# A change to a kernel

A Trainium2 kernel in Tile. Each change is traced through the code before it is run; then its result is given, and at the end why.

## The inputs

From the reference program:

~~~python
D_MODEL = 1024
BATCH = 1
SEQ = 128
DEPTH = 2
DEC_BATCH = 1
DEC_SEQ = 1024
PAST_LEN = 256
GRID_W = 64
N_EVEN = (DEPTH + 1) // 2
N_ODD = DEPTH // 2
DA_HEADS = 4
DA_QK = 64
DA_V = 2 * DA_QK
DA_WIDTH = DA_HEADS * DA_V
S5_WIDTH = D_MODEL - DA_WIDTH
S5_CH = 16
S5_GROUPS = S5_WIDTH // S5_CH
S5_STATE = 64
IN_WIDTH = 3 * DA_WIDTH + S5_WIDTH
POOL_WINDOWS = (2, 4, 8, 16)
POOL_GROUPS = len(POOL_WINDOWS)
POOL_CH = D_MODEL // POOL_GROUPS
FF_HIDDEN = 4 * D_MODEL
N_MOD = 6
ROPE_BASE = 10000.0
Q_BLOCK = 128
EPS = 1e-6
kernel_name = 'hybrid_diffattn_s5_pool_diffusion_step'
~~~

The reference program's inputs, by name, type and shape:

~~~text
x_prompt: float32 [1, 128, 1024]
x_sample: float32 [1, 1024, 1024]
cache_k: float32 [1, 1, 256, 4, 128]
cache_v: float32 [1, 1, 256, 4, 128]
state_s5: float32 [1, 1, 2, 32, 64, 2]
c: float32 [1, 1024]
c_ctx: float32 [1024]
mod_w: float32 [2, 1024, 6144]
mod_b: float32 [2, 6144]
norm_g: float32 [2, 2, 1024]
mix_w_in: float32 [1, 1024, 2048]
mix_w_out: float32 [1, 1024, 1024]
diff_lambda_qk: float32 [1, 4, 64]
diff_subln_g: float32 [1, 128]
s5_lambda_re: float32 [1, 2, 32, 64]
s5_lambda_im: float32 [1, 2, 32, 64]
s5_log_dt: float32 [1, 2, 32]
s5_b_re: float32 [1, 2, 32, 64, 16]
s5_b_im: float32 [1, 2, 32, 64, 16]
s5_c_re: float32 [1, 2, 32, 16, 64]
s5_c_im: float32 [1, 2, 32, 16, 64]
s5_d: float32 [1, 512]
s5_w_glu: float32 [1, 512, 512]
pool_w: float32 [1, 4, 256, 256]
pool_scale: float32 [1, 1024]
ff_w1: float32 [2, 1024, 4096]
ff_w2: float32 [2, 4096, 1024]
final_norm_g: float32 [1024]
~~~

## The kernel

This version passes the check below. Parts that the changes do not touch are left out, as marked.

~~~python
import math
import numpy as np
import concourse.bass as bass
import concourse.tile as tile
from concourse import mybir
from concourse.masks import make_identity
F32 = mybir.dt.float32
F32R = mybir.dt.float32r
I32 = mybir.dt.int32
AF = mybir.ActivationFunctionType
ALU = mybir.AluOpType
AX = mybir.AxisListType
PSUM = bass.MemoryType.PSUM
DRAM = bass.MemoryType.DRAM
D = 1024
KT = 8
TL, TX = 1024, 128
NTOK = TL + TX
NB = 3
BN = 384
BX = BN + 2
HEADS = 4
PAST = 256
KEYS = TL + PAST
G = 32
C8 = 8
NCL, NCX = TL // C8, TX // C8
CX0 = NCL + 2
UC = CX0 + NCX
NPS = 3 * G + 256 + 2 * KT
SLOTS = UC + 1
BBN = 512 + 4 * UC
FF = 4096
NFF = FF // 128
EPS = 1e-6
RB = 3
CV = 5
SC = lambda n: (0, 0) if n < 4 else (2, 2)
PIN = "TPVSA"
PINA = "T"
L0 = (3,)
MI = 4
CMB = "A"
SO = 1
FP = (range(8), range(8), ())
TS = 4
T0 = 1
TABV = (0,)
SH1 = 3
YV = (0,)
GF = (True, True)
SQV = ()
SQP = ()
LS = 4
NS = 22
KH = (0, 3)
KN = {5: 0, 32: 3}
NP = 2
NQ = 0
MODT = (0, 1, 2, 3, 4, 5, 10, 11)
MODV = ((24, 40),)
TB = 3
MB = 2
LAM_INIT = 0.8 - 0.6 * math.exp(-0.3 * 0)
WINDOWS = (2, 4, 8, 16)
MAGIC = 12582912.0
SEGS = [[(0, BN, 0)], [(0, BN, 0)], [(0, 256, 0), (256, BN, 1)]]
def build(nc, tc, a, o, probe=None):
    pinned = set()
    class Engine:
        def __init__(self, name, e):
            self.name, self.e = name, e
        def __getattr__(self, op):
            f = getattr(self.e, op)
            def call(*args, **kw):
                ins = f(*args, **kw)
                if self.name in pinned:
                    tc.keep_in_program_order(ins)
                return ins
            return call
    V, A, T, P, S_ = (Engine(n, e) for n, e in (("V", nc.vector), ("A", nc.scalar), ("T", nc.tensor),
# ... lines 82 to 84 left out
    def pr(name, ap):
        if probe is not None:
            probe(nc, name, ap)
    class Pool:
        def __init__(self, name, side=None, space=None, waits="tile"):
            kw = dict(name=name, bufs=1)
            if waits is not None:
                kw["reuse_waits"] = waits
            if space is not None:
                kw["space"] = space
            if side is not None:
                kw["side"] = side
            self.cm = tc.tile_pool(**kw)
            self.p = self.cm.__enter__()
        def __call__(self, shape, dt, name, bufs=1, tag=None):
            return self.p.tile(shape, dt, name=name, tag=tag or name, bufs=bufs)
        def close(self):
            self.cm.__exit__(None, None, None)
    def tt(e, out, x, y, op):
        return e.tensor_tensor(out, x, y, op=op)
    def stt(e, out, x, s, y, op0, op1):
        e.scalar_tensor_tensor(out, x, s, y, op0=op0, op1=op1)
# ... lines 107 to 115 left out
    K = Pool("consts", side="left")
    ident = K([128, 128], F32, "ident")
    make_identity(nc, ident)
    ones32 = K([128, 32], F32, "ones32")
    V.memset(ones32, 1.0)
    selbc = K([128, 128], F32, "selbc")
# ... lines 122 to 127 left out
    def part(n, pat=None, **kw):
        v = pk_[0][:, off[0]:off[0] + n]
        off[0] += n
        return v.rearrange(pat, **kw) if pat else v
# ... lines 132 to 141 left out
    modc = [K([128, 48, 2], F32, f"modc{l}") for l in range(2)]
    avec = [K([128, KT, 2], F32, f"avec{i}") for i in range(4)]
    gps = K([128, KT, 2], F32, "gps")
    W = Pool("W", side="left")
    turns = [0]
    def raw_tile(shape, dt=F32):
        turns[0] = (turns[0] + 1) % 3
        return W(shape, dt, "raw", bufs=2) if turns[0] else W(shape, dt, "raw1")
    WA = [Pool("WA", side="left")]
    WB = [2]
    GB = [2]
    YB = [3]
    H = Pool("H", side="left")
    UR = Pool("u", side="left")
    ar8, ai8, ar16, ai16 = (UR([128, 2, G], F32, nm) for nm in ("ar8", "ai8", "ar16", "ai16"))
    def u_tile():
        return UR([128, C8, UC], F32, "U", bufs=4)
    pmm = Pool("pmm", side="left", space=PSUM)
    psn = Pool("psn", side="left", space=PSUM)
    def bcast(ap, shape):
        return ap.to_broadcast(shape)
    def table_set(name):
        return nc.scalar.preload_act_table_set(name)
    table_set("silu_and_others")
    IT = Pool("inT", side="right")
    inT = IT([128, G, 2, 128], F32, "inT")
    S = Pool("s5p", side="right")
# ... lines 169 to 177 left out
    V.memset(csil[:, :, 2:32], 0.0)
    ms_tile = lambda: S([128, 512], F32, "ms", bufs=2)
    def mod_steps(layer, n, rawp=None, resp=None):
        gp = lambda shape, nm: psn(shape, F32, nm, bufs=GB[0], tag="g")
        pm = []
        raws = {}
        def load(k2):
            raws[k2] = (rawp or (lambda: raw_tile([128, 2, 512])))()
            dma(raws[k2], a["mod_w"][MODT.index(n), k2])
        def quarter(k2):
            if k2 == 0:
                pm.append(gp([128, 512], "pm"))
            if k2 not in raws:
                load(k2)
            raw = raws[k2]
            for j in range(2):
                k = 2 * k2 + j
                g = k % 4
                T.matmul(pm[0][32 * g:32 * g + 32], csil[:, k], raw[:, j], start=k < 4, stop=k >= 4,
                         tile_position=(0, 32 * g))
            if k2 == 3:
                pm.append(ms_tile())
                last_ms[0] = A.activation(pm[1], pm[0], AF.Copy)
        def result():
            ms = pm[1]
            p2 = resp() if resp else gp([128, 4, 2], "p2")
            for j in range(4):
                last_p2[0] = T.matmul(p2[:, j], ms[:, 128 * j:128 * j + 128], sel2, start=True, stop=True)
            tt(V, modc[layer][:, 4 * n:4 * n + 4], p2,
               modb[:, layer, 4 * n:4 * n + 4, None].to_broadcast([128, 4, 2]), ALU.add)
        return [lambda k2=k2: quarter(k2) for k2 in range(4)] + [result, load]
    def mod_chunk(layer, n, rawp=None):
        for f in mod_steps(layer, n, rawp)[:5]:
            f()
    def scale_vec(i):
        layer, half = divmod(i, 2)
        s = modc[layer][:, (3 * half + 1) * 8:(3 * half + 2) * 8]
        stt(V, avec[i], s, 1.0, ng[:, i, :, None].to_broadcast([128, KT, 2]), ALU.add, ALU.mult)
    last_bc = [None]
    last_p2 = [None]
    last_ms = [None]
    def norm_sums(xb, sq, s4, done=False):
        if not done:
            A.activation(s4, xb[0], AF.Square)
            for k in range(1, KT):
                A.activation(sq(k), xb[k], AF.Square)
                tt(V, s4, s4, sq(k, True), ALU.add)
            pb = psn([128, BN], F32, "npb", bufs=GB[0], tag="g")
            last_bc[0] = T.matmul(pb, selbc, s4, start=True, stop=True)
            return pb
        ps = psn([128, BN], F32, "nps", bufs=GB[0], tag="g")
        for k in range(KT):
            g = k % 4
            T.matmul(ps[32 * g:32 * g + 32], ones32, sq(k, True), start=k < 4, stop=k >= 4, tile_position=(0, 32 * g))
        A.activation(s4, ps, AF.Copy)
        pb = psn([128, BN], F32, "npb", bufs=GB[0], tag="g")
        last_bc[0] = T.matmul(pb, selbc, s4, start=True, stop=True)
        return pb
    def norm_root(pb, y, u):
        A.activation(y, pb, AF.Ln, bias=epsc)
        A.activation(y, y, AF.Exp, scale=-0.5)
        tt(V, u, y, y, ALU.mult)
        stt(V, u, pb, epsc, u, ALU.add, ALU.mult)
        V.tensor_scalar(u, u, -0.5, 1.5, op0=ALU.mult, op1=ALU.add)
        tt(V, y, y, u, ALU.mult)
        return y
    def sq_tile(more=False):
        last = []
        def sq(k, again=False):
            if not again:
                last[:] = [hid([128, BN], F32, ("ph", "pl")[k % 2]) if more else HP([128, BN], F32, "r", bufs=2)]
            return last[0]
        return sq
    def norm_stats(xb, more=False):
        pb = norm_sums(xb, sq_tile(more), HP([128, BN], F32, "s", bufs=2))
        return norm_root(pb, HP([128, BN], F32, "y", bufs=YB[0]), HP([128, BN], F32, "s", bufs=2))
    def gains(i, b, k0, xs, hi, lo):
        for k, (x_, h_, l_) in enumerate(zip(xs, hi, lo), k0):
            for s0, s1, r in SEGS[b]:
                g, xk = avec[i][:, k, r:r + 1], x_[:, s0:s1]
                act = A.activation(h_[:, s0:s1], xk, AF.Copy, scale=g)
                stt(V, l_[:, s0:s1], xk, g, h_[:, s0:s1], ALU.mult, ALU.subtract)
        return act
    def shift_columns(s, hi, lo):
        A.activation(hi[:, :, BN:BX], s, AF.Copy)
        tt(V, lo[:, :, BN:BX], s, hi[:, :, BN:BX], ALU.subtract)
    parts = lambda t: [t[:, k] for k in range(t.shape[1])]
    def weights(src, shape, scale=None, nm="w", nb=None, pool=None):
        return split(load_raw(src, shape), shape, scale, nm, nb, pool)
    def load_raw(src, shape):
        raw = raw_tile(shape)
        dma(raw, src)
        return raw
    def split(raw, shape, scale=None, nm="w", nb=None, pool=None):
        pool, nb = pool or WA[0], nb or WB[0]
        hi = pool(shape, F32R, nm + "h", bufs=nb)
        lo = pool(shape, F32R, nm + "l", bufs=nb)
        if scale is None:
            A.activation(hi, raw, AF.Copy)
            tt(V, lo, raw, hi, ALU.subtract)
        else:
            A.activation(hi, raw, AF.Copy, scale=scale)
            stt(V, lo, raw, scale, hi, ALU.mult, ALU.subtract)
        return hi, lo
    def mm3(p, w, x, nk, order=None):
        n = 0
        for k in order or range(nk):
            for wi, xi in ((0, 0), (0, 1), (1, 0)):
                last = T.matmul(p, w[wi][:, k], x[xi][k], start=n == 0, stop=n == 3 * nk - 1)
                n += 1
        return last
    hb, wu, ys = [], [], []
    xh = [H([128, 2, BX if 6 < i < 11 else BN], F32, f"x{i}") for i in range(12)]
    xs = [[xh[i][:, k, :BN] for i in range(4 * b, 4 * b + 4) for k in range(2)] for b in range(NB)]
    nraw = [0]
    def rawx():
        nraw[0] += 1
        if nraw[0] % (RB + MB) < MB:
            t = S([128, C8, UC], F32, "mraw", tag="usm", bufs=2)
            return t.rearrange("p s c -> p (s c)")[:, :1024].rearrange("p (j n) -> p j n", j=2)
        return raw_tile([128, 2, 512])
    def load_x(b, q):
        for i in range(4 * b, 4 * b + 4):
            q(xh[i][:, :, :BN], a["x"][b][:, 2 * (i % 4):2 * (i % 4) + 2])
    scratch = lambda: u_tile().rearrange("p s c -> p (s c)")[:, :BN]
    sqs = {}
    def squares_x(b, ks):
        if b not in sqs:
            sqs[b] = H([128, KT, BX if b else BN], F32, f"sq{b}", tag=f"hi{min(b + 1, 2)}")[:, :, :BN]
        for k in ks:
            if (b, k) in SQV:
                tt(V, sqs[b][:, k], xs[b][k], xs[b][k], ALU.mult)
            elif (b, k) in SQP:
                tt(P, sqs[b][:, k], xs[b][k], xs[b][k], ALU.mult)
            else:
                A.activation(sqs[b][:, k], xs[b][k], AF.Square)
    def sums(b):
        return norm_sums(xs[b], lambda k, again=False: sqs[b][:, k], scratch(), True)
    def root(b, pb):
        ys.append(norm_root(pb, H([128, BN], F32, f"y{b}"), scratch()))
    def split_x(b):
        hi, lo = H([128, KT, BX if b == 2 else BN], F32R, f"hi{b}"), []
        if b == 0:
            squares_x(b, range(2 * LS))
        for n in range(4 * b, 4 * b + 4):
            k = 2 * (n % 4)
            if b == 0 and k + 2 * LS < KT:
                squares_x(b, (k + 2 * LS, k + 2 * LS + 1))
            l_ = H([128, 2, BX if b == 2 else BN], F32R, f"lo{n}", tag=f"x{n - 1 if n else 12}")
            act = gains(0, b, k, xs[b][k:k + 2], parts(hi[:, k:k + 2]), parts(l_))
            if b == 2:
                shift_columns(modc[0][:, k:k + 2], hi[:, k:k + 2], l_)
            lo.extend(parts(l_))
        hb.append((parts(hi), lo))
        return act
    res = lambda: psA([128, 4, 128], F32, "pt", bufs=2)[:, :, :2]
    m2, m3 = mod_steps(0, 2, rawx, res), mod_steps(0, 3, rawx, res)
    for f in m2[:4]:
# ... lines 336 to 344 left out
    wr.append(load_raw(a["w_in"][1], [128, KT, 128]))
    wu.append(split(wr[0], [128, KT, 128]))
    with tc.issue_after(last_ms[0].ins):
        load_x(1, dma2)
    act = split_x(0)
    wu.append(split(wr[1], [128, KT, 128]))
    def expf(y, x, n):
        t = S([128, 36], F32, "ex_t")[:, :n]
# ... lines 353 to 356 left out
        V.tensor_scalar(k, t, 1.4426950408889634, MAGIC, op0=ALU.mult, op1=ALU.add)
# ... lines 358 to 361 left out
        V.tensor_scalar(p, r, cf[7], None, op0=ALU.mult)
        for i in (6, 5, 4, 3, 2, 1):
            stt(V, p, p, cf[i], r, ALU.add, ALU.mult)
        V.tensor_scalar(p, p, 1.0, None, op0=ALU.add)
        V.tensor_scalar(k, k, 127.0 + 8388608.0, None, op0=ALU.add)
        V.tensor_scalar(k.bitcast(I32), k.bitcast(I32), 23, None, op0=ALU.logical_shift_left)
# ... lines 368 to 390 left out
    V.tensor_scalar(kk, kk, MAGIC, None, op0=ALU.add)
# ... lines 392 to 407 left out
    tt(V, pw[:, :, 1], trig, mag[:, None, :].to_broadcast([128, 2, G]), ALU.mult)
    def cmul(e, ore, oim, xr, xi, yr, yi, tmp, neg_im=False):
        tt(e, ore, xr, yr, ALU.mult)
        tt(e, tmp, xi, yi, ALU.mult)
        tt(e, ore, ore, tmp, ALU.subtract)
        tt(e, oim, xr, yi, ALU.mult)
        tt(e, tmp, xi, yr, ALU.mult)
        tt(e, oim, oim, tmp, ALU.add)
# ... lines 416 to 474 left out
    def table(src, pwr, g0, n, x, tmp):
        sh = [128, n, C8, 16]
        q = lambda j: pwr[:, j, :, g0:g0 + n].rearrange("p s g -> p g s")[:, :, :, None].to_broadcast(sh)
        w = lambda j: src[j][:, g0:g0 + n, None, :].to_broadcast(sh)
        return x[:, 0], x[:, 1], tmp.rearrange("p (g s h) -> p g s h", g=n, s=C8), q, w
    def in_table(oc, after):
        g0 = 4 * oc
        xr, xi, tmp, q, w = table((bb[:, 0], bb[:, 1]), pin, g0, 4, S([128, 2, 4, C8, 16], F32, "in_ri", bufs=TB),
# ... lines 483 to 492 left out
    def project(w, b):
        p = pmm([128, BX], F32, "pmm", bufs=4)
        last = mm3(p[:, :BX if b == 2 else BN], w, hb[b], KT)
        if b == 2:
            cf = K([128, 2], F32, "pcf", bufs=2)
            A.activation(cf, p[:, BN:BX], AF.Copy)
            return p[:, :BN], last, cf
        return p[:, :BN], last
    U = [u_tile() for i in range(4)]
# ... lines 502 to 530 left out
    R = Pool("mix", side="left")
    ST = R([128, G, 2, SLOTS], F32, "ST").rearrange("p g r s -> p r g s")
    def carry(e, g0, n, m, t1, t2):
        k = UC // 2
        cur, nxt = ST[:, :, g0:g0 + n, 2 - m:2 - m + 2 * k - 1:2], ST[:, :, g0:g0 + n, 3 - m:3 - m + 2 * k - 1:2]
        sh = [128, 2, n, k]
        tt(e, t1, cur, ar8[:, :, g0:g0 + n, None].to_broadcast(sh), ALU.mult)
        tt(e, t2, cur[:, ::-1], ai8[:, :, g0:g0 + n, None].to_broadcast(sh), ALU.mult)
        tt(e, t1, t1, t2, ALU.add)
        tt(e, nxt, nxt, t1, ALU.add)
    wq = {}
    def proj_load(i):
        if i < 12:
            wq[i] = W([128, KT, 128], F32, "raw1")
            dma(wq[i], a["w_in"][4 + i])
    def proj_split(i):
        if i < 12:
            wq[i] = split(wq[i], [128, KT, 128], scale=0.125 if i % 3 == 0 else None)
# ... lines 549 to 574 left out
    RP = Pool("rope", side="right")
# ... lines 576 to 579 left out
    A.activation(ncim, ncim, AF.Copy, scale=-1.0)
# ... lines 581 to 584 left out
        def products():
            e = V if i in TABV else P
            tt(e, xr, q(0), w(0), ALU.mult)
            tt(e, tmp, q(1), w(1), ALU.mult)
            tt(e, xr, xr, tmp, ALU.add)
            tt(e, xi, q(0), w(1), ALU.mult)
            tt(e, tmp, q(1), w(0), ALU.mult)
            tt(e, xi, xi, tmp, ALU.subtract)
# ... lines 593 to 641 left out
    psn = Pool("psn", side="left", space=PSUM)
    GB[0] = 3
    late = [None]
    def finish(f):
        if late[0]:
            late[0]()
        late[0] = f
    def keys_in(h):
        kk_ = H([128, 2, PAST], F32R, "chl", tag="x11") if h in KH else rp([128, 2, PAST], F32R, "chl")
        raw = kk_.bitcast(F32)[:, 1]
        dma(raw, a["cache_k"][h])
        def last():
            A.activation(kk_[:, 0], raw, AF.Copy)
            tt(V, kk_[:, 1], raw, kk_[:, 0], ALU.subtract)
            dma(kS[h].rearrange("i x m r c -> (x m r) i c")[:, :, TL:KEYS], kk_.bitcast(F32))
        finish(last)
    step = [0]
    def scan(n):
        for _ in range(n):
            if step[0] < NCL // 2:
                scan_step(step[0])
                step[0] += 1
    def unscaled(b, p, cf, z):
        tt(V, z, p, ys[b], ALU.mult)
        scan(SC(n)[0])
        for s0, s1, q in SEGS[b]:
            A.activation(z[:, s0:s1], z[:, s0:s1], AF.Identity, bias=cf[:, q:q + 1])
    def qk_block(h, kind, b, p, cf, mid):
# ... lines 670 to 679 left out
        scan(SC(n)[1])
        def last():
            hl = zz
            if kind == 1 and b == 2:
# ... lines 684 to 698 left out
    def v_block(h, b, p, cf, mid):
# ... lines 700 to 703 left out
        scan(SC(n)[1])
        def last():
            if b == 2:
                dma(o["nv"][h], z[:, 256:384])
            pt = pvt([128, 3, 128], F32, "pvt", bufs=1)
            for j in range(3):
                T.transpose(pt[:, j], z[:, 128 * j:128 * j + 128], ident)
            A.activation(vv, pt, AF.Copy)
            if b < 2:
                dma(vS[h][:, 3 * b:3 * b + 3], vv)
            else:
                dma(vS[h][:, 6:8], vv[:, 0:2])
                dma(vS[h][:, 10:11], vv[:, 2:3])
        finish(last)
    def out_tiles(oc):
        if oc % 2 == 0:
            m = UR([128, BBN], F32, "mE", tag="bb")
            ori = S3([128, 2, 4, 128], F32, "ori", tag="craw")
            return (ori[:, 0], ori[:, 1]), m[:, :512].rearrange("p (g x) -> p g x", g=4), (
                UR([128, 2, 2, UC], F32, "E", tag="pout"), m[:, 512:].rearrange("p (r g c) -> p r g c", r=2, g=2))
        ori = [S3([128, 4, 128], F32, nm, tag="in_ri", bufs=2) for nm in ("orr", "oii")]
        return ori, S3([128, 4, 128], F32, "mt"), [W([128, 2, 2, UC], F32, "E", tag="raw", bufs=2) for _ in range(2)]
    def out_load(oc, ori, mt):
        g0 = 4 * oc
        for r, x in enumerate(ori):
            dma(x, oS[r, g0:g0 + 4].rearrange("g p m -> p g m"))
        dma(mt, mS[g0:g0 + 4].rearrange("g s h x -> (s h) g x"))
    def out_states(oc, g2, E):
        gg = 4 * oc + 2 * g2
        A.activation(E[0:64], ST[0:64, :, gg:gg + 2, 0:UC], AF.Copy)
        A.activation(E[64:128, :, :, 0:NCL], ST[64:128, :, gg:gg + 2, 0:NCL][:, :, :, ::-1], AF.Copy)
        A.activation(E[64:128, :, :, CX0:UC], ST[64:128, :, gg:gg + 2, CX0:UC][:, :, :, ::-1], AF.Copy)
        V.memset(E[64:128, :, :, NCL:CX0], 0.0)
# ... lines 737 to 751 left out
    def load_head(h):
        Q = [HB([128, NTOK], F32R, f"Q{m}", bufs=2) for m in range(2)]
# ... lines 754 to 758 left out
        def rows(t, r0, src):
            for x in range(2):
                dma(t[r0 + 32 * x:r0 + 32 * x + 32].bitcast(F32), src[x])
# ... lines 762 to 775 left out
    def mod_load(j):
        i, j = divmod(j, 4)
        if i < 4:
            if j == 0:
                mods[i] = mod_steps(0, MODT[4 + i], mraw)
            mods[i][5](j)
    def before(n):
# ... lines 783 to 793 left out
        if 0 <= oc < 8:
            out_products(oc, *outs.pop(oc))
    def after(n):
        i, k = divmod(n, 3)
        for m in range(G // 2):
            if tab_at(m) == n:
                tabs[m] = s5_table(m)
                tabs[m][0]()
        oc = n - NS
        if 0 <= oc < 8:
            assert step[0] >= NCL // 2
            ori, mt, E = outs[oc] = out_tiles(oc)
            out_load(oc, ori, mt)
    def post(n):
        oc = n + 1 - NS
        if 0 <= oc < 8:
            assert step[0] >= NCL // 2
            for g2 in range(2):
                carry(V, 4 * oc + 2 * g2, 2, 2, *(RP([128, 2, 2, UC // 2], F32, nm) for nm in ("sc1", "sc2")))
        oc = n - NS
        if 0 <= oc < 8:
            for g2 in range(2):
                out_states(oc, g2, outs[oc][2][g2])
# ... lines 817 to 819 left out
    for i in range(12):
# ... lines 821 to 825 left out
        for b in (2, 0, 1):
# ... lines 827 to 835 left out
            if n == NS + 9:
# ... lines 837 to 839 left out
                HB = Pool("heads", side="right")
                KL = [[HB([128, KEYS + TX], F32R, f"Kl{j}{m}") for m in range(2)] for j in range(2)]
# ... lines 842 to 856 left out
    for _ in loads:
# ... lines 858 to 865 left out
    BA = Pool("blkA", side="left")
    ga = [BA([128, KT, BX], F32R, "blk", bufs=3) for _ in range(NB)]
    AT = Pool("att", side="right")
# ... lines 869 to 871 left out
    SP = [pS([128, KEYS], F32, f"SP{m}") for m in range(2)]
# ... lines 873 to 890 left out
    def top(i, m):
        n = KEYS if work[i][1] < 8 else TX
        V.tensor_reduce(cur[i][0][:, m:m + 1], SP[m][:, 0:n], AX.X, ALU.max, negate=True)
    def exps(i, m):
        nm, ll, ee = cur[i]
        n = KEYS if work[i][1] < 8 else TX
        e = AT([128, KEYS], F32, f"e{m}", bufs=4 - 2 * m)
        sum_ = ll[:, 0:1] if m else hd[work[i][0]][4][:, work[i][1]:work[i][1] + 1]
        last_set[0] = A.activation(e[:, :n], SP[m][:, 0:n], AF.Exp, bias=nm[:, m:m + 1], accum_out=sum_)
        ee.append(e[:, :n])
    def ratio(i):
        h, qb = work[i]
        ll = cur[i][1]
        cf = AT([128, 1], F32, "cf", bufs=2)
        V.reciprocal(cf, ll)
        V.tensor_scalar(cf, cf, hd[h][4][:, qb:qb + 1], lamn, op0=ALU.mult, op1=ALU.mult)
        cur[i] = (cf, cur[i][2])
    def combine(i):
        cf, ee = cur.pop(i)
        stt(V, ee[0], ee[1], cf, ee[0], ALU.mult, ALU.add)
        st[i] = ee[0]
    wt = {}
    def turn(i, k0):
        if k0 == 0:
            wt[i] = AT([128, 10, 128], F32, "wt", bufs=2)
        n = 4 if work[i][1] < 8 else 1 - k0 // 4
        if n == 0:
            return
        pt = pT([128, 4, 128], F32, "tp", bufs=2)
        for j in range(n):
            T.transpose(pt[:, j], st[i][:, 128 * (k0 + j):128 * (k0 + j + 1)], ident)
        A.activation(wt[i][:, k0:k0 + n], pt[:, :n], AF.Copy)
# ... lines 923 to 934 left out
        def copies():
            if two:
                A.activation(wt[t][:, 8:10], po[:, 0:2], AF.Copy)
            if i >= 0:
                if h not in ofs:
                    ofs[h] = RP([128, 9, 128], F32, "of", tag=("cos", "sin")[h % 2]), AT([128, 4, 9], F32, "vv", bufs=2)
                A.activation(ofs[h][0][:, qb], po[:, 2], AF.Copy)
        def squares():
            if i >= 0:
                of, vv = ofs[h]
                V.scalar_tensor_tensor(RP([128, 128], F32, "sq", tag="sc1"), of[:, qb], 1.0, of[:, qb], op0=ALU.mult,
                                       op1=ALU.mult, accum_out=vv[:, 3, qb:qb + 1])
# ... lines 947 to 953 left out
        V.tensor_scalar(y.bitcast(I32), v.bitcast(I32), 1, None, op0=ALU.logical_shift_right)
# ... lines 955 to 981 left out
        for _ in range(4 if i else 5):
# ... lines 983 to 986 left out
        P.tensor_scalar(uf, uf, 0.044715, 1.0, op0=ALU.mult, op1=ALU.add)
        tt(P, uf, uf, yf, ALU.mult)
        yield
        A.activation(uf, uf, AF.Tanh, scale=math.sqrt(2.0 / math.pi))
# ... lines 991 to 1021 left out
    loads, norms, done = None, [], None
# ... lines 1023 to 1060 left out
        done = values(t, v) if t >= 0 else None
# ... lines 1062 to 1075 left out
        for _ in g:
# ... lines 1077 to 1097 left out
    XP = Pool("xp", side="left")
    BB = Pool("blkB", side="left")
    HP = Pool("hid", side="right")
    V.memset(selbc, 1.0 / D)
    psn = Pool("ps2", side="left", space=PSUM)
    GB[0] = 2
    YB[0] = 3
# ... lines 1105 to 1110 left out
    WB[0] = 3
    p1 = lambda shape: psn(shape, F32, "p1", bufs=2)
    p2 = lambda shape: psn(shape, F32, "p2", bufs=4)
    hid = lambda shape, dt, nm: HP(shape, dt, nm, bufs=4)
    cb = HP([128, 2, D], F32, "cb")
    def kinds():
        for r in range(2):
            for hf in range(2):
                p = p1([128, 512])
                for k in range(4):
                    T.matmul(p[:, 128 * k:128 * k + 128], csil[:, 4 * hf + k, r:r + 1].to_broadcast([128, 128]),
                             ident, start=True, stop=True)
                A.activation(cb[:, r, 512 * hf:512 * hf + 512], p, AF.Copy)
    nv = [0]
    def mod_vec(layer, t):
        raw = raw_tile([128, D])
        dma(raw, a["mod_v"][nv[0]])
        nv[0] += 1
        for r in range(2):
            V.scalar_tensor_tensor(HP([128, D], F32, "mj"), raw, 1.0, cb[:, r], op0=ALU.mult, op1=ALU.mult,
                                   accum_out=modc[layer][:, t, r:r + 1])
    def mod_bias(layer, t0, t1):
        m = modc[layer][:, t0:t1]
        tt(V, m, m, modb[:, layer, t0:t1, None].to_broadcast([128, t1 - t0, 2]), ALU.add)
    x, ah = [], []
    blk2 = lambda: (BA([128, KT, BX], F32R, "blk", bufs=3), BB([128, KT, BX], F32R, "blk", bufs=3))
    for b in range(NB):
        t = BB([128, KT, BX], F32R, "blk", bufs=3)
        for k in range(4):
            src = hid([128, BN], F32, ("ph", "pl")[k % 2])
            dma(src, cS[k][:, b * BN:(b + 1) * BN])
            A.activation(t[:, k, :BN], src, AF.Copy)
# ... lines 1143 to 1146 left out
    def mm_cat(p, w, b):
        n = 0
        for k in (4, 5, 6, 7, 0, 1, 2, 3):
            t, j = (ah[b], k) if k < 4 else (ga[b], k - 4)
            for wi, xi in ((0, 0), (0, 1), (1, 0)):
                T.matmul(p, w[wi][:, k], t[:, 4 * xi + j, :BN], start=n == 0, stop=n == 23)
                n += 1
    def add_to(b, k, p, gate):
        for s0, s1, r in SEGS[b]:
            stt(V, x[b][:, k, s0:s1], p[:, s0:s1], gate[:, k, r:r + 1], x[b][:, k, s0:s1], ALU.mult, ALU.add)
    rr = [None] * NB
    def norm_block(i, b):
        hi, lo = blk2()
        gains(i, b, 0, parts(x[b]), parts(hi), parts(lo))
        if b == 0:
            shift_columns(modc[i // 2][:, 24 * (i % 2):24 * (i % 2) + 8], hi, lo)
        rr[b] = norm_stats(parts(x[b]))
        return hi, lo
    def norm_pieces(i, b, out, first):
        hi, lo = blk2()
        out.append((hi, lo))
        y = rr[b] = HP([128, BN], F32, "y", bufs=YB[0])
        def split_(k):
            gains(i, b, k, *(parts(t[:, k:k + 2]) for t in (x[b], hi, lo)))
            if b == 0 and k == KT - 2:
                shift_columns(modc[i // 2][:, 24 * (i % 2):24 * (i % 2) + 8], hi, lo)
        if first:
            for k in range(0, KT, 2):
                split_(k)
            yield
        pb = norm_sums(parts(x[b]), sq_tile(), HP([128, BN], F32, "s", bufs=2))
        yield
        norm_root(pb, y, HP([128, BN], F32, "s", bufs=2))
        if not first:
            for k in range(0, KT, 2):
                yield
                split_(k)
    h1, nps = [], []
    wo = {}
    order = [(d, b) for d in range(6) for b in range(NB)] + [(d, b) for b in range(NB) for d in range(6, KT)]
    t0, t1 = MODV[0]
    for n, (d, b) in enumerate(order):
        if n == 3:
            kinds()
# ... lines 1191 to 1195 left out
        for dd in range(d, min(d + 2, KT)):
            if dd not in wo:
                wo[dd] = weights(a["w_out"][dd], [128, KT, 128], nm="w2", nb=3, pool=W2)
        p = p2([128, BN])
        mm_cat(p, wo[d], b)
        add_to(b, d, p, modc[0][:, 16:24])
        if d == KT - 1 and b < NB - 1:
            nps.append(norm_pieces(1, b, h1, GF[b]))
        elif d == KT - 1:
            h1.append(norm_block(1, b))
        if nps and next(nps[0], 0) == 0:
            nps.pop(0)
    def mlp(layer, h, after, extra=None):
        gate = modc[layer][:, 40:48]
        prev = None
        y = list(rr)
        def second(w2, b, hd_):
            for d in range(KT):
                p = p2([128, BN])
                n = 0
                for j in range(2):
                    for wi, hi_ in ((0, 0), (0, 1), (1, 0)):
                        T.matmul(p, w2[j][wi][:, d], hd_[j][hi_], start=n == 0, stop=n == 5)
                        n += 1
                add_to(b, d, p, gate)
        for c in range(NFF // 2):
            w1 = [weights(a["w1"][layer, 2 * c + j], [128, KT, 128]) for j in range(2)]
            w2 = []
            for j in range(2):
                raw = raw_tile([128, KT, 128])
                dma(raw, a["w2"][layer, 2 * c + j].rearrange("p (k m) -> p k m", k=KT))
                hi = W2([128, KT, 128], F32R, "w2h", bufs=3)
                lo = W2([128, KT, 128], F32R, "w2l", bufs=3)
                A.activation(hi, raw, AF.Copy)
                tt(V, lo, raw, hi, ALU.subtract)
                w2.append((hi, lo))
            cf = []
            for b in range(NB):
                hh = []
                for j in range(2):
                    n = BX if b == 0 else BN
                    p = p1([128, BX])
                    mm3(p[:, :n], w1[j], [parts(t[:, :, :n]) for t in h[b]], KT)
                    if b == 0:
                        cf.append(HP([128, 2], F32, "cf", bufs=6))
                        V.tensor_copy(cf[j], p[:, BN:BX])
                    r = HP([128, BN], F32, "r", bufs=2)
                    tt(V, r, p[:, :BN], y[b], ALU.mult)
                    for s0, s1, q in SEGS[b]:
                        A.activation(r[:, s0:s1], r[:, s0:s1], AF.Relu, bias=cf[j][:, q:q + 1])
                    ph = hid([128, BN], F32R, "ph")
                    A.activation(ph, r, AF.Square)
                    s = HP([128, BN], F32, "s", bufs=2)
                    tt(V, s, r, r, ALU.mult)
                    pl = hid([128, BN], F32R, "pl")
                    tt(V, pl, s, ph, ALU.subtract)
                    hh.append((ph, pl))
                if extra is not None:
                    extra(c, b)
                if prev is not None:
                    second(*prev)
                    if c == NFF // 2 - 1 and b > 0:
                        after(b - 1)
                prev = (w2, b, hh)
        second(*prev)
        after(NB - 1)
    hs = []
    def after_mlp0(b):
        if b == 0:
            scale_vec(2)
            scale_vec(3)
            tt(V, gps, modc[1][:, 16:24], pscale[:, :, None].to_broadcast([128, KT, 2]), ALU.mult)
        if b < 2:
            hs.append(norm_block(2, b))
        else:
            nps.append(norm_pieces(2, 2, hs, True))
            next(nps[0])
    def mods_1(c, b):
        if c < 12:
            for t in ((0, 1), (2,), (3,))[b]:
                mod_vec(1, 4 * c + t)
            if c == 11 and b == 2:
                mod_bias(1, 0, 48)
    for g in nps:
        for _ in g:
            pass
    nps.clear()
    mlp(0, h1, after_mlp0, mods_1)
    mx = HP([128, 2 * D], F32, "mx", tag="cb")
    band = mx[:, 0:512].rearrange("p (g t) -> p g t", g=4)
    dma(band, a["band"])
    pws = [weights(a["pool_w"][i], [128, 4, 256], nm="w2", nb=3, pool=W2) for i in range(2)]
    yn = list(rr)
    def shift_products(r):
        c = (HP([128, D], F32, "mj") if r else mx[:, 1024:]).rearrange("p (g t) -> p g t", g=4)
        for gp in range(2):
            p = p1([128, 2, 256])
            for gi in range(2):
                n = 0
                for kk in range(2):
                    for hi_, wi in ((0, 0), (0, 1), (1, 0)):
                        T.matmul(p[:, gi], hs[0][hi_][:, 4 * gp + 2 * gi + kk, BN + r:BN + r + 1].to_broadcast([128, 128]),
                                 pws[gp][wi][:, 2 * gi + kk], start=n == 0, stop=n == 5)
                        n += 1
            A.activation(c[:, 2 * gp:2 * gp + 2], p, AF.Copy)
        return c
    csh = [None, None]
    def window_products(i):
        s0 = 112 * i if i < 9 else TL
        b, e = divmod(s0, BN)
        if i in (0, SH1):
            csh[i > 0] = shift_products(int(i > 0))
        if e + 128 <= BN:
            yr = yn[b][0:1, e:e + 128]
        else:
            yr = HP([1, 128], F32, "yr")
            V.tensor_copy(yr[:, 0:BN - e], yn[b][0:1, e:BN])
            V.tensor_copy(yr[:, BN - e:128], yn[b + 1][0:1, 0:128 - BN + e])
        py = psn([128, 1], F32, "py", bufs=GB[0], tag="g")
        T.matmul(py, yr, ones32[0:1, 0:1], start=True, stop=True)
        yc = HP([128, 1], F32, "yc", bufs=3)
        A.activation(yc, py, AF.Copy)
        if e + 128 <= BN:
            ht = [t[:, :, e:e + 128] for t in hs[b]]
        else:
            ht = [raw_tile([128, KT, 128], F32R) for _ in range(2)]
            n = BN - e
            for j in range(2):
                V.tensor_copy(ht[j][:, :, 0:n], hs[b][j][:, :, e:BN])
                V.tensor_copy(ht[j][:, :, n:128], hs[b + 1][j][:, :, 0:128 - n])
        ys = []
        for gp in range(2):
            p = p1([128, 2, 256])
            for gi in range(2):
                g = 2 * gp + gi
                n = 0
                for kk in range(2):
                    for hi_, wi in ((0, 0), (0, 1), (1, 0)):
                        T.matmul(p[:, gi], ht[hi_][:, 2 * g + kk], pws[gp][wi][:, 2 * gi + kk], start=n == 0, stop=n == 5)
                        n += 1
            for gi in range(2):
                yt = hid([128, 256], F32, ("ph", "pl")[gi])
                cs_ = csh[i == 9][:, 2 * gp + gi]
                if (gi + 2 * gp) in YV:
                    stt(V, yt, p[:, gi], yc, cs_, ALU.mult, ALU.add)
                else:
                    A.activation(yt, p[:, gi], AF.Copy, scale=yc)
                    tt(P, yt, yt, cs_, ALU.add)
                ys.append(yt)
        return ys
    def window_means(i, ys):
        s0 = 112 * i if i < 9 else TL
        c0, c1 = (8 if 0 < i < 9 else 0), (120 if i < 8 else 128)
        for hf in range(2):
            p = p2([128, 4, 128])
            for d in range(4):
                g = 2 * hf + d // 2
                T.matmul(p[:, d, c0:c1], ys[g][:, 128 * (d % 2):128 * (d % 2) + 128], band[:, g, c0:c1],
                         start=True, stop=True)
            for d in range(4):
                dd = 4 * hf + d
                t0 = s0 + c0
                while t0 < s0 + c1:
                    b_ = t0 // BN
                    t1 = min(s0 + c1, (b_ + 1) * BN)
                    xs = x[b_][:, dd, t0 - b_ * BN:t1 - b_ * BN]
                    r = int(i == 9)
                    stt(V, xs, p[:, d, t0 - s0:t1 - s0], gps[:, dd, r:r + 1], xs, ALU.mult, ALU.add)
                    t0 = t1
    h2 = []
    ws = [window_products(0)]
    for i in range(10):
        if i < 9:
            ws.append(window_products(i + 1))
        window_means(i, ws[i])
        if i in (3, 6, 9):
            nps.append(norm_pieces(3, i // 3 - 1, h2, i == 9))
        for _ in range(NP if 0 < i < 9 else 20 if i else NQ):
            if nps and next(nps[0], 0) == 0:
                nps.pop(0)
    def final(b):
        y = norm_stats(parts(x[b]), b > 0)
        for k in range(KT):
            xk = x[b][:, k]
            if k not in FP[b]:
                stt(V, xk, xk, ng[:, 4, k:k + 1], y, ALU.mult, ALU.mult)
            else:
                A.activation(xk, xk, AF.Copy, scale=ng[:, 4, k:k + 1])
                tt(P, xk, xk, y, ALU.mult)
            dma(o["y"][b][:, k], xk)
    mlp(1, h2, final)
    tc_ln.__exit__(None, None, None)
    W2.close()
    WA[0].close()
    HP.close()
    psn.close()
    BB.close()
    XP.close()
# ... lines 1394 to 1397 left out
def rope_perm():
    p = np.zeros(128, np.int64)
    for m in range(2):
        for half in range(2):
            for r in range(16):
                i = m * 32 + half * 16 + r
                p[i] = m * 64 + half * 32 + r
                p[i + 64] = m * 64 + half * 32 + r + 16
    return p
# ... lines 1407 to 1423 left out
def band_table():
    e = np.zeros((128, 4, 128), np.float32)
    for g, w in enumerate(WINDOWS):
        for t in range(128):
            lo, hi = max(t - w // 2, 0), min(t + w // 2, 128)
            e[lo:hi, g, t] = np.float32(1.0) / np.float32(hi - lo)
            e[t, g, t] -= np.float32(1.0)
    return e
def layouts(inp):
    c = lambda x: np.ascontiguousarray(x)
    a = {}
    tok = np.concatenate([inp["x_sample"][0], inp["x_prompt"][0]], 0)
    a["x"] = c(tok.reshape(NB, BN, KT, 128).transpose(0, 3, 2, 1))
    sel2 = np.zeros((128, 2), np.float32)
    for j in range(4):
        sel2[32 * j, 0] = sel2[32 * j + 1, 1] = 1.0
    dp = lambda x: x[0].transpose(0, 2, 1).reshape(128, G)
    ldt = np.broadcast_to(inp["s5_log_dt"][0][:, None, :], (2, 64, G)).reshape(128, G)
    a["pack"] = c(np.concatenate([
# ... lines 1443 to 1482 left out
OUTS = {"y": (NB, 128, KT, BN), "nk": (HEADS, 128, TX), "nv": (HEADS, 128, TX), "ns": (128, 2, G)}
def results(r):
    c = np.ascontiguousarray
    tok = r["y"].transpose(0, 3, 2, 1).reshape(NTOK, D)
    perm = rope_perm()
    nk = np.empty_like(r["nk"])
    nk[:, perm] = r["nk"]
    return (c(tok[TL:][None]), c(tok[:TL][None]), c(nk.transpose(2, 0, 1)[None, None]),
            c(r["nv"].transpose(2, 0, 1)[None, None]),
            c(r["ns"].reshape(2, 64, 2, G).transpose(0, 3, 1, 2)[None, None]))
def kernel(**inputs):
# ... lines 1494 to 1498 left out
    a = {n: nc.dram_tensor(f"in_{n}_dram", v.shape, mybir.dt.from_np(v.dtype), kind="ExternalInput").ap()
         for n, v in arrays.items()}
    o = {n: nc.dram_tensor(f"out_{n}_dram", s, F32, kind="ExternalOutput").ap() for n, s in OUTS.items()}
# ... lines 1502 to 1506 left out
~~~

## The check

Each version is built for the chip and then run in the instruction-level simulator with its race detector on. The run must end, and the outputs must be finite and agree with the reference within bounds. A version can fail by a data race, a semaphore race, a deadlock, NaN or inf, wrong values, a read of memory that it has not written, or a refusal by the build. The simulator fills memory that was never written with NaN and refuses most reads of bytes that still belong to an earlier tile. Tile gives a tile its slot at its first write; tiles of one tag take their slots in the order in which the code first writes them, while other ready work may be reordered; a deadlock over slots is found when the kernel is built. The race detector takes semaphore waits and drains, with what follows from them, as order. Queue order serves between TensorE's matmuls and transposes, except in the row-tile case below; on another engine it does not order a compute instruction's write after an earlier compute instruction's read, whatever the distance. It also counts as data races, when nothing orders them, two engines on one PSUM bank and 32-partition quadrant, reads included; two matmuls from different row tiles of one tiling mode into one bank and quadrant; and two Pool instructions in which different Q7 cores both read or both write the same 16 partitions, the cores being counted from each operand's start partition. A wait on an engine's compute instruction covers its earlier compute instructions. Most reads of SBUF or PSUM bytes last written under another tensor's name are refused, padding included.

## Change 1, to the kernel above

~~~diff
--- before.py
+++ after.py
@@ -213,25 +213,17 @@
         layer, half = divmod(i, 2)
         s = modc[layer][:, (3 * half + 1) * 8:(3 * half + 2) * 8]
         stt(V, avec[i], s, 1.0, ng[:, i, :, None].to_broadcast([128, KT, 2]), ALU.add, ALU.mult)
-    last_bc = [None]
     last_p2 = [None]
     last_ms = [None]
-    def norm_sums(xb, sq, s4, done=False):
-        if not done:
-            A.activation(s4, xb[0], AF.Square)
-            for k in range(1, KT):
-                A.activation(sq(k), xb[k], AF.Square)
-                tt(V, s4, s4, sq(k, True), ALU.add)
-            pb = psn([128, BN], F32, "npb", bufs=GB[0], tag="g")
-            last_bc[0] = T.matmul(pb, selbc, s4, start=True, stop=True)
-            return pb
+    def norm_sums(sq):
         ps = psn([128, BN], F32, "nps", bufs=GB[0], tag="g")
         for k in range(KT):
             g = k % 4
-            T.matmul(ps[32 * g:32 * g + 32], ones32, sq(k, True), start=k < 4, stop=k >= 4, tile_position=(0, 32 * g))
+            T.matmul(ps[32 * g:32 * g + 32], ones32, sq[:, k], start=k < 4, stop=k >= 4, tile_position=(0, 32 * g))
+        s4 = scratch()
         A.activation(s4, ps, AF.Copy)
         pb = psn([128, BN], F32, "npb", bufs=GB[0], tag="g")
-        last_bc[0] = T.matmul(pb, selbc, s4, start=True, stop=True)
+        T.matmul(pb, selbc, s4, start=True, stop=True)
         return pb
     def norm_root(pb, y, u):
         A.activation(y, pb, AF.Ln, bias=epsc)
@@ -241,16 +233,6 @@
         V.tensor_scalar(u, u, -0.5, 1.5, op0=ALU.mult, op1=ALU.add)
         tt(V, y, y, u, ALU.mult)
         return y
-    def sq_tile(more=False):
-        last = []
-        def sq(k, again=False):
-            if not again:
-                last[:] = [hid([128, BN], F32, ("ph", "pl")[k % 2]) if more else HP([128, BN], F32, "r", bufs=2)]
-            return last[0]
-        return sq
-    def norm_stats(xb, more=False):
-        pb = norm_sums(xb, sq_tile(more), HP([128, BN], F32, "s", bufs=2))
-        return norm_root(pb, HP([128, BN], F32, "y", bufs=YB[0]), HP([128, BN], F32, "s", bufs=2))
     def gains(i, b, k0, xs, hi, lo):
         for k, (x_, h_, l_) in enumerate(zip(xs, hi, lo), k0):
             for s0, s1, r in SEGS[b]:
@@ -312,7 +294,7 @@
             else:
                 A.activation(sqs[b][:, k], xs[b][k], AF.Square)
     def sums(b):
-        return norm_sums(xs[b], lambda k, again=False: sqs[b][:, k], scratch(), True)
+        return norm_sums(sqs[b])
     def root(b, pb):
         ys.append(norm_root(pb, H([128, BN], F32, f"y{b}"), scratch()))
     def split_x(b):
@@ -1155,33 +1137,64 @@
         for s0, s1, r in SEGS[b]:
             stt(V, x[b][:, k, s0:s1], p[:, s0:s1], gate[:, k, r:r + 1], x[b][:, k, s0:s1], ALU.mult, ALU.add)
     rr = [None] * NB
-    def norm_block(i, b):
-        hi, lo = blk2()
-        gains(i, b, 0, parts(x[b]), parts(hi), parts(lo))
-        if b == 0:
-            shift_columns(modc[i // 2][:, 24 * (i % 2):24 * (i % 2) + 8], hi, lo)
-        rr[b] = norm_stats(parts(x[b]))
-        return hi, lo
-    def norm_pieces(i, b, out, first):
+    h1, nps, rooted, halved = [], [], set(), set()
+    def pull():
+        if nps and next(nps[0], 0) == 0:
+            nps.pop(0)
+    def until(what, i, b):
+        while (i, b) not in what:
+            pull()
+    def begin(g):
+        next(g)
+        nps.append(g)
+    def summer(b, acc, e):
+        def square(k):
+            if k == 0:
+                A.activation(acc, x[b][:, k], AF.Square)
+            else:
+                sq = HP([128, BN], F32, "r", bufs=2)
+                A.activation(sq, x[b][:, k], AF.Square)
+                tt(e, acc, acc, sq, ALU.add)
+        def means():
+            pb = psn([128, BN], F32, "npb", bufs=GB[0], tag="g")
+            T.matmul(pb, selbc, acc, start=True, stop=True)
+            return pb
+        return square, means
+    def norm_gen(i, b, out, order, e):
         hi, lo = blk2()
         out.append((hi, lo))
         y = rr[b] = HP([128, BN], F32, "y", bufs=YB[0])
+        square, means = summer(b, y, e)
         def split_(k):
             gains(i, b, k, *(parts(t[:, k:k + 2]) for t in (x[b], hi, lo)))
             if b == 0 and k == KT - 2:
                 shift_columns(modc[i // 2][:, 24 * (i % 2):24 * (i % 2) + 8], hi, lo)
-        if first:
+            if k == KT - 2:
+                halved.add((i, b))
+        if order == "both":
+            for k in range(KT):
+                square(k)
+                if k % 2:
+                    split_(k - 1)
+                yield
+        if order == "split":
             for k in range(0, KT, 2):
                 split_(k)
-            yield
-        pb = norm_sums(parts(x[b]), sq_tile(), HP([128, BN], F32, "s", bufs=2))
+                yield
+        if order != "both":
+            for k in range(0, KT, 2):
+                square(k)
+                square(k + 1)
+                yield
+        yield
+        pb = means()
         yield
         norm_root(pb, y, HP([128, BN], F32, "s", bufs=2))
-        if not first:
+        rooted.add((i, b))
+        if order == "sums":
             for k in range(0, KT, 2):
                 yield
                 split_(k)
-    h1, nps = [], []
     wo = {}
     order = [(d, b) for d in range(6) for b in range(NB)] + [(d, b) for b in range(NB) for d in range(6, KT)]
     t0, t1 = MODV[0]
@@ -1199,17 +1212,15 @@
         p = p2([128, BN])
         mm_cat(p, wo[d], b)
         add_to(b, d, p, modc[0][:, 16:24])
-        if d == KT - 1 and b < NB - 1:
-            nps.append(norm_pieces(1, b, h1, GF[b]))
-        elif d == KT - 1:
-            h1.append(norm_block(1, b))
-        if nps and next(nps[0], 0) == 0:
-            nps.pop(0)
+        if d == KT - 1:
+            begin(norm_gen(1, b, h1, "split", P))
+        else:
+            pull()
     def mlp(layer, h, after, extra=None):
         gate = modc[layer][:, 40:48]
         prev = None
         y = list(rr)
-        def second(w2, b, hd_):
+        def second(w2, b, hd_, post=None):
             for d in range(KT):
                 p = p2([128, BN])
                 n = 0
@@ -1218,6 +1229,9 @@
                         T.matmul(p, w2[j][wi][:, d], hd_[j][hi_], start=n == 0, stop=n == 5)
                         n += 1
                 add_to(b, d, p, gate)
+                if post:
+                    next(post)
+                pull()
         for c in range(NFF // 2):
             w1 = [weights(a["w1"][layer, 2 * c + j], [128, KT, 128]) for j in range(2)]
             w2 = []
@@ -1233,12 +1247,16 @@
             for b in range(NB):
                 hh = []
                 for j in range(2):
+                    if c == 0:
+                        until(halved, 2 * layer + 1, b)
                     n = BX if b == 0 else BN
                     p = p1([128, BX])
                     mm3(p[:, :n], w1[j], [parts(t[:, :, :n]) for t in h[b]], KT)
                     if b == 0:
                         cf.append(HP([128, 2], F32, "cf", bufs=6))
                         V.tensor_copy(cf[j], p[:, BN:BX])
+                    if c == 0:
+                        until(rooted, 2 * layer + 1, b)
                     r = HP([128, BN], F32, "r", bufs=2)
                     tt(V, r, p[:, :BN], y[b], ALU.mult)
                     for s0, s1, q in SEGS[b]:
@@ -1250,6 +1268,7 @@
                     pl = hid([128, BN], F32R, "pl")
                     tt(V, pl, s, ph, ALU.subtract)
                     hh.append((ph, pl))
+                    pull()
                 if extra is not None:
                     extra(c, b)
                 if prev is not None:
@@ -1257,8 +1276,9 @@
                     if c == NFF // 2 - 1 and b > 0:
                         after(b - 1)
                 prev = (w2, b, hh)
-        second(*prev)
-        after(NB - 1)
+        last = after(NB - 1)
+        second(*prev, last)
+        nps.append(last)
     hs = []
     def after_mlp0(b):
         if b == 0:
@@ -1266,20 +1286,15 @@
             scale_vec(3)
             tt(V, gps, modc[1][:, 16:24], pscale[:, :, None].to_broadcast([128, KT, 2]), ALU.mult)
         if b < 2:
-            hs.append(norm_block(2, b))
+            begin(norm_gen(2, b, hs, "split", P))
         else:
-            nps.append(norm_pieces(2, 2, hs, True))
-            next(nps[0])
+            return norm_gen(2, b, hs, "both", P)
     def mods_1(c, b):
         if c < 12:
             for t in ((0, 1), (2,), (3,))[b]:
                 mod_vec(1, 4 * c + t)
             if c == 11 and b == 2:
                 mod_bias(1, 0, 48)
-    for g in nps:
-        for _ in g:
-            pass
-    nps.clear()
     mlp(0, h1, after_mlp0, mods_1)
     mx = HP([128, 2 * D], F32, "mx", tag="cb")
     band = mx[:, 0:512].rearrange("p (g t) -> p g t", g=4)
@@ -1303,6 +1318,9 @@
     def window_products(i):
         s0 = 112 * i if i < 9 else TL
         b, e = divmod(s0, BN)
+        until(rooted, 2, b)
+        if e + 128 > BN:
+            until(rooted, 2, b + 1)
         if i in (0, SH1):
             csh[i > 0] = shift_products(int(i > 0))
         if e + 128 <= BN:
@@ -1369,12 +1387,19 @@
             ws.append(window_products(i + 1))
         window_means(i, ws[i])
         if i in (3, 6, 9):
-            nps.append(norm_pieces(3, i // 3 - 1, h2, i == 9))
-        for _ in range(NP if 0 < i < 9 else 20 if i else NQ):
-            if nps and next(nps[0], 0) == 0:
-                nps.pop(0)
-    def final(b):
-        y = norm_stats(parts(x[b]), b > 0)
+            begin(norm_gen(3, i // 3 - 1, h2, "split" if i == 9 else "sums", V if i == 9 else P))
+        for _ in range(4 if i else 0):
+            pull()
+    def final_gen(b):
+        y = HP([128, BN], F32, "y", bufs=YB[0])
+        square, means = summer(b, y, V)
+        for k in range(KT):
+            square(k)
+            yield
+        yield
+        pb = means()
+        yield
+        norm_root(pb, y, HP([128, BN], F32, "s", bufs=2))
         for k in range(KT):
             xk = x[b][:, k]
             if k not in FP[b]:
@@ -1383,7 +1408,15 @@
                 A.activation(xk, xk, AF.Copy, scale=ng[:, 4, k:k + 1])
                 tt(P, xk, xk, y, ALU.mult)
             dma(o["y"][b][:, k], xk)
+            yield
+    def final(b):
+        if b < 2:
+            begin(final_gen(b))
+        else:
+            return final_gen(b)
     mlp(1, h2, final)
+    while nps:
+        pull()
     tc_ln.__exit__(None, None, None)
     W2.close()
     WA[0].close()
~~~

### Trace

1. Hunks in order.
- `last_bc` and the `done` argument go. `norm_sums(sq)` takes one tensor and calls `scratch()` after its eight matmuls.
- `sq_tile` and `norm_stats` go.
- `sums(b)` passes `sqs[b]`.
- `norm_block` and `norm_pieces` become `norm_gen`, with `pull`, `until`, `begin`, `summer` and the sets `rooted` and `halved`. It touches HP tags "y", "r", "s", tag "blk" in BA and BB, PSUM tag "g", `x`, `rr`.
- The output projection begins "split" generators for b = 0, 1, 2.
- `mlp`: `second` gets `post` and pulls; `until` appears in c == 0; the last `after` is called before the last `second`.
- `after_mlp0` and `final` return a generator for b = 2. The drain loop before the first `mlp` goes.
- The window loop gets `until(rooted, 2, ...)`, new generators at i = 3, 6, 9 and four pulls per trip after the first.
- `while nps: pull()` comes before `tc_ln.__exit__`.

2. Early norm. `sq[:, k]` reads what `sqs[b][:, k]` gave before. `scratch()` is called later, but its first write is still the activation after the matmuls, so its place in tag "U" does not move. Row and column use is unchanged: `tile_position=(0, 32 * g)` gives four column tiles of one row tile. Whether left-out lines name `last_bc` or call `norm_sums` the old way cannot be seen; no printed line does.

3. Does `acc` hold the full sum? k = 0 writes `acc` by Square on A. k = 1..7 write a fresh "r" tile and add it. `means` multiplies by `selbc`, set to `1.0 / D`, over all 128 partitions, giving the mean of 1024 squares. `acc` is the y tile: F32 [128, 384], written before its first read. `norm_root` then overwrites y from `pb`, which depends on the matmul that read y. The add on P touches SBUF only, legal for GpSimd, and always starts at partition 0, so each Q7 core keeps its own 16 partitions. Engine crossings are tensor accesses that Tile sees and guards.

4. Yield counts. `pull` pops only when `next(nps[0], 0) == 0`; a bare yield gives None, so a live generator stays. As `post`, "both" must survive eight `next` calls. d = 0: `add_to` on x[2][:, 0], then square(0). d = 1: square(1), `split_(0)`. d = 7: square(7), `split_(6)`, and the eighth yield. Each read column has just received its last addition. `final_gen(2)` also has eight yields in its square loop. Neither raises StopIteration, and neither is in `nps` before `nps.append(last)`, so no generator is advanced twice.

5. Can `until` spin for ever? Before the first mlp, all of (1,0), (1,1), (1,2) are begun, so the FIFO reaches each. `nps.append(last)` precedes `window_products(0)`, so (2,2) is queued. (3,0..2) are begun at i = 3, 6, 9, before `mlp(1)`. Every order adds to both sets: "sums" adds `halved` in its last split. It terminates.

6. Is x changed under a pending norm? Layer 0, c = 0: x[0] is first written by `second` during b = 1, after `until(rooted, 1, 0)`; x[1] and x[2] likewise. For "sums", splits follow `rooted`, but `until(halved, 3, b)` precedes each `mm3`, hence the `second` of that block. In the windows, means(0) follows products(0), which roots (2,0). Means(3) writes tokens 344 to 455, reaching x[1]; products(3) has s0 = 336, and 336 + 128 > 384 roots (2,1). Means(6) writes up to 791; products(6), e = 288, roots (2,2). "split" and "both" finish their splits before rooting, so the hs reads are covered as well.

7. Is x complete when layer 3's norms begin? i = 3 reaches token 455, past 384. i = 6 reaches 791, past 768. i = 9 does the 128 prompt tokens, and i = 8 went to 1023. All complete.

8. "blk" slots: can a new hi wait for a reader issued later? BA has three and BB three. (1,0) takes those of ga[0] and ah[0]; `order` puts d = 6, 7 for b = 0 together, and the begin comes after d = 7. (2,0) begins in c = 15, b = 1, after both `mm3` calls of b = 0. (2,2) starts after both of b = 2. (3,0) needs hs[0]; its readers are products 0 to 3 and `shift_products(1)` at i = SH1 = 3, all issued before the begin. (3,1) needs hs[1], last read by products(6), issued in trip 5. (3,2) needs hs[2], last read by products(9), issued in trip 8. No cycle.

9. "y" slots, three. Could (2,2), which writes y at once, steal from (2,1), whose y is written late? All three old y tiles have had their last readers when `last` is made: the b = 2 multiply of c = 15 comes before it. Three freed slots serve three tiles in any order. (3,0) takes that of y(2,0), last read by products(3); (3,1) that of y(2,1), last read by products(6). The final tiles follow b = 0, 1, 2 of c = 15 in the same way.

10. Tags "r", "s" and "g". No "r" or "s" tile is held across a yield: square uses its "r" at once and `norm_root` its "s". In `mlp`, pulls stand after `hh.append` or before `r` is made. `pb` is held across one yield, but only by the queue head, since `post` never reaches `means`. `py` then has the second "g" bank and is read at once.

11. The order in which lists fill. `hs` and `h2` get entries at each first `next`: 0, 1, 2. `yn = list(rr)` comes after `mlp`, when rr[2] is set. In `mlp(1)`, `y = list(rr)` sees all three. `shift_columns` precedes `halved.add`, so h[0]'s columns BN to BX are written before `mm3` with n = BX and before `shift_products`. For blocks 1 and 2 these columns are never read.

12. Scales. `scale_vec(2)`, `scale_vec(3)` and `gps` run in `after_mlp0(0)` before the first begin; `mod_bias(1, 0, 48)` is at c = 11, well before c = 15. For (1,0) the first split stands where the earlier one stood.

13. The finals. `final_gen(0)` rewrites x[0] after `second` for b = 0 of c = 15, and nothing adds to x[0] later. The closing loop drains all, inside the Ln/Exp context, before the pools close. New tiles keep old shapes and tags, so space does not grow.

14. Weighing. The riskiest new access is the read of x[b] by a half-finished norm while window or MLP additions write x. It is closed by `add_to` before `next(post)` in the last `second`, by `until(rooted, 2, b)` and `until(rooted, 2, b + 1)` in the windows, and by `until(halved, ...)` and `until(rooted, ...)` in c == 0. The slot orders close as well. What remains is an unseen use of the removed names. The forecast is a pass.

Verdict before the run: it passes the check (chance of passing: 86 in 100).

### Result

The version passed the check. It also gave the right result on a Trainium2 chip.

## Why change 1 passed

A near version read memory that it had not written, or went out of bounds:

~~~text
RuntimeError: Attempt to read data for sbuf tensor blk_7426 (id: 953) accessed memory that's potentially conflicting with
  - wh_3692 (line 100, 
~~~

From that version to this one:

~~~diff
--- before.py
+++ after.py
@@ -1138,10 +1138,10 @@
             stt(V, x[b][:, k, s0:s1], p[:, s0:s1], gate[:, k, r:r + 1], x[b][:, k, s0:s1], ALU.mult, ALU.add)
     rr = [None] * NB
-    h1, nps, rooted = [], [], set()
+    h1, nps, rooted, halved = [], [], set(), set()
     def pull():
         if nps and next(nps[0], 0) == 0:
             nps.pop(0)
-    def until_rooted(i, b):
-        while (i, b) not in rooted:
+    def until(what, i, b):
+        while (i, b) not in what:
             pull()
     def begin(g):
@@ -1170,4 +1170,6 @@
             if b == 0 and k == KT - 2:
                 shift_columns(modc[i // 2][:, 24 * (i % 2):24 * (i % 2) + 8], hi, lo)
+            if k == KT - 2:
+                halved.add((i, b))
         if order == "both":
             for k in range(KT):
@@ -1246,4 +1248,6 @@
                 hh = []
                 for j in range(2):
+                    if c == 0:
+                        until(halved, 2 * layer + 1, b)
                     n = BX if b == 0 else BN
                     p = p1([128, BX])
@@ -1253,5 +1257,5 @@
                         V.tensor_copy(cf[j], p[:, BN:BX])
                     if c == 0:
-                        until_rooted(2 * layer + 1, b)
+                        until(rooted, 2 * layer + 1, b)
                     r = HP([128, BN], F32, "r", bufs=2)
                     tt(V, r, p[:, :BN], y[b], ALU.mult)
@@ -1315,7 +1319,7 @@
         s0 = 112 * i if i < 9 else TL
         b, e = divmod(s0, BN)
-        until_rooted(2, b)
+        until(rooted, 2, b)
         if e + 128 > BN:
-            until_rooted(2, b + 1)
+            until(rooted, 2, b + 1)
         if i in (0, SH1):
             csh[i > 0] = shift_products(int(i > 0))
~~~

The easiest place to break is the first `mm3` of `mlp(0, h1, ...)`. `norm_gen(1, 0, h1, "split", P)` needs four advances to write all eight k, and `shift_columns` comes only with `split_(6)`. By the printed lines it gets three: `begin` at (7,0), then a `pull()` at (6,1) and at (6,2). The items at (7,1) and (7,2) call `begin` on other generators. The old loop that drained `nps` before the `mlp` is gone.

So k = 6 and 7, and columns BN to BX of every k, would still be unwritten. Block 0 uses `n = BX`, so even the matmul of k = 0 reads two of those columns.

`until(halved, 2 * layer + 1, b)` before `mm3` advances the queue until `halved.add((i, b))`, which follows both the split of `KT - 2` and `shift_columns`.

The near version had only `until_rooted(2 * layer + 1, b)`, placed after `mm3`. A Python-time write traced after the read gives Tile nothing to wait for. Its message names a `blk` tile whose bytes conflict with `wh_3692`, which fits such a read; that it is block 0 of the first `mlp` is likely, since the printed message does not give the reader.

The deciding rule is the check's own: most reads of SBUF or PSUM bytes last written under another tensor's name are refused, and this matmul's would be among them.

The trace in hindsight. The forecast was right. Steps 6 and 11 decided it: they place `until(halved, ...)` before `mm3` and `shift_columns` before `halved.add`. They did not count that block 0 has had only three of its four split advances there, which is what makes the guard necessary. Steps 2 and 14 left open whether unseen lines use the removed names, and the pass settles that for this build. The slot arguments of steps 8 and 9 are borne out, as no deadlock was found.

To carry over. When a block's writes are spread over generator steps and a drain loop is removed, count the steps taken before each reader and check that a guard stands before the read itself, not merely before a later use of the norm.
